# A change to a kernel

A Trainium2 kernel in Tile. Each change is traced through the code before it is run; then its result is given, and at the end why.

## The inputs

From the reference program:

~~~python
D_MODEL = 1024
BATCH = 1
SEQ = 512
DEPTH = 1
HG_HEADS = 4
HG_KDIM = 128
HG_VDIM = 128
HG_KWIDTH = HG_HEADS * HG_KDIM
HG_WIDTH = HG_HEADS * HG_VDIM
DA_HEADS = 4
DA_HEAD_DIM = 64
DA_WIDTH = DA_HEADS * 2 * DA_HEAD_DIM
MIX_WIDTH = HG_WIDTH + DA_WIDTH
IN_SIZES = (HG_KWIDTH, HG_KWIDTH, HG_WIDTH, HG_WIDTH, DA_WIDTH, DA_WIDTH, DA_WIDTH)
IN_WIDTH = sum(IN_SIZES)
D_FF = -(-8 * D_MODEL // (3 * 256)) * 256
CHUNK = 64
Q_BLOCK = 128
EPS = 1e-6
N_MOD = 6
HEAD_DIM = 64
NSA_HEADS = 8
NSA_KV_GROUPS = 2
NSA_REP = NSA_HEADS // NSA_KV_GROUPS
SB_HEADS = 8
CMP_BLOCK = 32
CMP_STRIDE = 16
CMP_HIDDEN = 2 * HEAD_DIM
SEL_BLOCK = 64
SEL_TOPK = 8
WINDOW = 512
SEL_Q_CHUNK = 64
D_FF_2 = -(-8 * D_MODEL // (3 * 256)) * 256
RMS_EPS = 1e-6
NEG_INF = -1e30
FORCE_PRIORITY = 1e4
ATTN_SCALE = 1.0 / math.sqrt(HEAD_DIM)
NSA_Q_DIM = NSA_HEADS * HEAD_DIM
NSA_KV_DIM = 6 * NSA_KV_GROUPS * HEAD_DIM
NSA_GATE_DIM = 3 * NSA_HEADS
SB_QKV_DIM = 3 * SB_HEADS * HEAD_DIM
def setup_inputs(seed=0):
    out = dict(first_inputs(seed))
    for name, value in second_inputs(seed + 1).items():
        if name != "x":
            out[name + "_2"] = value
    return out
def setup_inputs(seed=0):
    import zlib
    import numpy as np
    out = dict(_drawn_inputs(seed))
    spreads = {}
    factors = {'b_ada': 4.121,
     'norm1_w': 7.383,
     'hgrn_gnorm_w': 8.0,
     'diff_lambda_q1': 4.001,
     'diff_lambda_k1': 64.0,
     'diff_lambda_q2': 64.0,
     'diff_subln_w': 64.0,
     'norm2_w': 8.0,
     'cmp_pos_k_2': 200.0,
     'cmp_pos_v_2': 23.843,
     'diff_lambda_k2': 8.0}
    for name, (base, spread) in spreads.items():
        noise = np.random.default_rng([zlib.crc32(name.encode()), seed]).standard_normal(out[name].shape)
        drawn = base * np.exp(spread * noise) if base else spread * noise
        out[name] = __import__('jax').numpy.asarray(drawn.astype(out[name].dtype))
    for name, factor in factors.items():
        out[name] = (out[name] * factor).astype(out[name].dtype)
    return out
~~~

## The kernel

This version passes the check below. Parts that the changes do not touch are left out, as marked.

~~~python
from contextlib import ExitStack
import concourse.bass as bass
import concourse.tile as tile
from concourse import mybir
from concourse._compat import with_exitstack
F32 = mybir.dt.float32
F32R = mybir.dt.float32r
U8 = mybir.dt.uint8
I32 = mybir.dt.int32
AF = mybir.ActivationFunctionType
ALU = mybir.AluOpType
AX = mybir.AxisListType
P = 128
T = 512
KC = 8
NFF = 22
HFF = 11
EPS = 1e-6
NEG = -1e30
G_SLOTS = 48
HALF = (slice(0, 256), slice(256, 512))
LN_EXP = "natural_log_exp_and_others"
V_BADA1, V_BADA2 = 0, 48
# ... lines 24 to 29 left out
class Kern:
    def __init__(self, ctx, tc, d):
        self.tc, self.nc, self.d = tc, tc.nc, d
        e = ctx.enter_context
        self.cp = e(tc.tile_pool(name="cp", bufs=1))
        self.sm = e(tc.tile_pool(name="sm", bufs=24))
        self.wp = e(tc.tile_pool(name="wp", bufs=4))
# ... lines 37 to 39 left out
        self.ps = e(tc.tile_pool(name="ps", bufs=1, space=bass.MemoryType.PSUM))
# ... lines 41 to 52 left out
    def after(self, later, earlier):
        self.tc.add_manual_dep(later.ins, earlier.ins.name,
                               mybir.DependencyInfo(mybir.DependencyClass.NoSync, mybir.DependencyReason.DATA),
                               reason="table order")
    def act(self, out, in_, func, **kw):
        ins = self.nc.scalar.activation(out, in_, func, **kw)
        if func in self.TABLE:
            self.after(ins, self.table)
            self.acts.append(ins)
    def nm(self, s):
        self.uid += 1
        return f"{s}_{self.uid}"
    def g(self, dt=F32, s="g"):
        return self.gp.tile([P, T], dt, name=self.nm(s), tag="g")
    def psd(self):
        return self.ps.tile([P, T], F32, name=self.nm("pd"), tag="d", bufs=3)
    def pss(self):
        return self.ps.tile([P, T], F32, name=self.nm("psc"), tag="s", bufs=2)
    def pst(self):
        return self.ps.tile([P, T], F32, name=self.nm("pt"), tag="t", bufs=2)
    def pso(self):
        return self.ps.tile([P, T], F32, name=self.nm("po"), tag="o", bufs=1)
    def small(self, n, s="sm"):
        return self.sm.tile([P, n], F32, name=self.nm(s), tag=f"sm{n}")
    def tick(self, c):
        self.clk += c
        while self.pend and self.pend[0][0] <= self.clk:
            self.pend.pop(0)[1]()
    def later(self, delay, fn):
        self.pend.append((self.clk + delay, fn))
        self.pend.sort(key=lambda x: x[0])
    def flush(self):
# ... lines 85 to 117 stand in the diff
            tail = nxt()
        yield from tail
    def consts(self):
# ... lines 121 to 126 left out
        gp.affine_select(out=self.ident, in_=self.ident, pattern=[[-1, P]], compare_op=ALU.is_equal,
                         fill=0.0, base=0, channel_multiplier=1)
        self.ones = cp.tile([P, P], F32, name="ones")
        gp.memset(self.ones, 1.0)
    def consts_dist(self):
# ... lines 132 to 137 left out
        gp.affine_select(out=self.dist, in_=self.dist, pattern=[[-1, T]], compare_op=ALU.is_ge,
                         fill=1e33, base=384, channel_multiplier=1)
    def consts_hgrn(self, bp):
# ... lines 141 to 146 left out
        for h in (64, 32, 16, 8, 4, 2, 1):
            nb = P // (2 * h)
            m = self.ap.tile([P, P], F32, name=f"lmf{h}", tag="S")
# ... lines 150 to 152 left out
            gp.affine_select(out=mv, in_=mv, pattern=[[-2 * h, nb], [0, 2], [0, h]], compare_op=ALU.is_ge,
                             fill=0.0, base=0, channel_multiplier=1)
            gp.affine_select(out=mv, in_=mv, pattern=[[2 * h, nb], [0, 2], [0, h]], compare_op=ALU.is_ge,
                             fill=0.0, base=h - 1, channel_multiplier=-1)
# ... lines 157 to 162 left out
    def consts_stick(self, bp):
# ... lines 164 to 177 left out
        gp.affine_select(out=self.zmask, in_=self.zmask, pattern=[[1, P]], compare_op=ALU.is_gt,
                         fill=NEG, base=0, channel_multiplier=-1)
    def ada_begin(self, blk, bp):
# ... lines 181 to 186 left out
        self.mods[blk] = [self.cp.tile([P, 8], F32, name=f"mod{blk}_{w}") for w in range(6)]
# ... lines 188 to 205 left out
    def ada(self, n):
        for _ in range(n):
            next(self.adaq, None)
    def stat(self, acc, src, first, pool=True, scale=None):
        nc = self.nc
        kw = {} if scale is None else {"scale": scale}
# ... lines 212 to 230 stand in the diff
            self.nc.tensor.matmul(ps[:, c + i : c + i + 1], acc[:, i * P : (i + 1) * P], self.ones[:, 0:1],
                                  start=True, stop=True)
    def bcast(self, y, n):
# ... lines 234 to 241 left out
        R = self.g(s="R")[:, : n * P]
# ... lines 243 to 247 left out
        ps = self.pst()
        self.tok_sums(ps, 0, acc)
        return self.rstd_small(ps[:, 0:n], n, 1.0 / 1024.0)
    def rstd_small(self, sums, n, inv):
        m = self.small(n, "ms")
        self.nc.vector.tensor_scalar(m, sums, inv, EPS, op0=ALU.mult, op1=ALU.add)
        y = self.small(n, "rstd")
        self.rsqrt(y, m, n)
        return y
    def rstd2_a(self, acc, acc2):
        V = self.nc.vector
        n = acc.shape[1] // P
# ... lines 260 to 286 stand in the diff
        return [(self.g(F32R, "uh"), self.g(F32R, "ul")) for _ in range(KC)]
    def scale1(self, out, sc, vcol, k0, k1):
        self.nc.vector.scalar_tensor_tensor(out[:, k0:k1], sc[:, k0:k1], 1.0, self.vec[:, vcol + k0 : vcol + k1],
                                            op0=ALU.add, op1=ALU.mult)
    def load_w(self, src, n):
        nc = self.nc
        wf = self.wp.tile([P, 1024], F32, name=self.nm("wf"), tag="wf")
        nc.sync.dma_start(wf[:, :n], src)
        wh = self.wp.tile([P, 1024], F32R, name=self.nm("wh"), tag="wh")
        wl = self.wp.tile([P, 1024], F32R, name=self.nm("wl"), tag="wl")
# ... lines 297 to 299 left out
    def mm3(self, out, lh, ll, rh, rl, start, stop):
        mm = self.nc.tensor.matmul
        mm(out, lh, rh, start=start, stop=False)
        mm(out, lh, rl, start=False, stop=False)
        mm(out, ll, rh, start=False, stop=stop)
        c = 0.648 * rh.shape[1] / T
        self.tick(c)
        return c
    def load_t(self, srcs):
        w = []
        for src, n in srcs:
            wh, wl = self.load_w(src, n * P)
            for j in range(n):
                w.append((wh[:, j * P : (j + 1) * P], wl[:, j * P : (j + 1) * P]))
        return w
    def mm_t(self, ps, w, x, ts=slice(0, T)):
        for i, (wh, wl) in enumerate(w):
            yield self.mm3(ps[:, ts], wh, wl, x[i][0][:, ts], x[i][1][:, ts], i == 0, i == len(w) - 1)
    def seq(self, jobs):
        jobs = iter(jobs)
        nxt = next(jobs, None)
        w = None if nxt is None else self.load_t(nxt[0])
        while nxt is not None:
            cur, wc = nxt, w
            nxt = next(jobs, None)
            if nxt is not None:
                w = self.load_t(nxt[0])
            ps = self.psd()
            yield from self.mm_t(ps, wc, cur[1])
            cur[2](ps)
    def run(self, gen):
        for _ in gen:
            pass
# ... lines 333 to 358 stand in the diff
            self.nc.scalar.copy(o, ps)
        else:
            self.act(o, ps, AF.Copy, scale=scale)
# ... lines 362 to 368 stand in the diff
            self.residual(h[m], ps, gate[:, m : m + 1])
            stat(m, slice(0, T))
# ... lines 371 to 377 stand in the diff
                ps = self.psd()
# ... lines 379 to 386 stand in the diff
                              [self.psd, self.psd, self.psd, self.pss])
        assert not self.pend
        self.epoch("silu_and_others")
        for half in range(2):
            act, sgs = [], []
            def gated(p):
                sg = self.g(s="sg")
                self.act(sg, p, AF.Silu)
                sgs.append(sg)
            def upped(p):
                sg = sgs[-1]
                nc.vector.tensor_tensor(sg, sg, p, op=ALU.mult)
                act.append(self.split(sg))
                self.ada(per)
            f0 = half * HFF
            if half == 0:
                for i in range(2):
                    gated(ps[2 * i])
                    upped(ps[2 * i + 1])
                f0 = 2
            jobs = []
            for f in range(f0, (half + 1) * HFF):
                jobs += [([(gate[f], KC)], u, gated), ([(up[f], KC)], u, upped)]
            self.run(self.seq(jobs))
            def srcs(m):
                w = self.d[f"down{blk}"][m, half]
                return [(w[:, : 6 * P], 6), (w[:, 6 * P :], 5)]
            if half == 0:
                self.run(self.seq([(srcs(m), act, lambda p, m=m: self.residual(h[m], p, g2[:, m : m + 1]))
# ... lines 416 to 435 stand in the diff
        nc.vector.tensor_copy(kl[b : b + 64, :n], kl[a : a + 64, :n])
        return kh, kl
    def scores(self, ps, q, i, k, w):
# ... lines 439 to 441 left out
    def softmax_blk(self, pr, mn, rs, q, k, bias, i):
        nc = self.nc
        w = P * (i + 1)
        ps = self.pss()
        self.scores(ps[:, :w], q, i, k, w)
        sn = self.ap.tile([P, T], F32, name=self.nm("S"), tag="S")
        nc.vector.tensor_tensor_reduce(out=sn[:, :w], in0=ps[:, :w], in1=bias[:, T - w :], scale=-1.0, scalar=1e38,
                                       op0=ALU.add, op1=ALU.min, accum_out=mn[:, i : i + 1])
        self.act(pr[:, self.OFF[i] : self.OFF[i] + w], sn[:, :w], AF.Exp, bias=mn[:, i : i + 1],
                 scale=-1.0, accum_out=rs[:, i : i + 1])
    def prob(self):
        return self.ap.tile([P, 1280], F32, name=self.nm("P"), tag="P", bufs=5)
# ... lines 454 to 463 left out
    def blk(self, i):
# ... lines 465 to 467 left out
        ps = self.pst()
# ... lines 469 to 471 left out
        pt = self.ap.tile([P, T], F32, name=self.nm("PT"), tag="PT", bufs=4)
# ... lines 473 to 478 left out
        b = self.ap.tile([P, T], F32, name=self.nm("al"), tag="al")
        self.nc.gpsimd.tensor_scalar(b, self.dist, -slope, None, op0=ALU.mult)
        return b
    def head_norm(self, po, mul_col, extra, res, gate=None, wide=False):
        nc = self.nc
        V = nc.vector
# ... lines 485 to 487 left out
        on = self.ap.tile([P, T], F32, name=self.nm("on"), tag="PT", bufs=4)
# ... lines 489 to 502 left out
        if wide:
# ... lines 504 to 506 left out
            V.scalar_tensor_tensor(m, ss, 1.0 / P, c2, op0=ALU.mult, op1=ALU.add)
# ... lines 508 to 512 left out
            self.rsqrt(y, m, 4)
            V.tensor_tensor(y, y, c, op=ALU.mult)
        else:
# ... lines 516 to 522 stand in the diff
        o = self.g(s="oT")
        if gate is not None:
            V.scalar_tensor_tensor(o, pt, mul_col, gate, op0=ALU.mult, op1=ALU.mult)
# ... lines 526 to 533 stand in the diff
        def prep():
            k, b = f, logf
            V.tensor_scalar(k, f, -1.0, 1.0, op0=ALU.mult, op1=ALU.add)
            V.tensor_tensor_scan(b, self.rmask, logf, 0.0, op0=ALU.mult, op1=ALU.add)
            st["A"] = self.g(s="A")
            nc.gpsimd.memset(st["A"], 0.0)
        k, b = f, logf
        def merge(lhs, rhs, lv):
            A = st["A"]
            ps = self.pss()
            for c in range(4):
                s = slice(c * P, (c + 1) * P)
                nc.tensor.matmul(ps[:, s], lhs[:, s], rhs[:, s], start=True, stop=True)
            if lv:
                def view(t):
                    return t.rearrange("p (b x h) -> p b x h", x=2, h=lv)[:, :, 1, :]
                V.copy_predicated(view(A), view(self.lmask[lv]), view(ps))
# ... lines 551 to 556 stand in the diff
            ev, bv, kv, qv = view(e), view(b), view(k), view(q)
            nb = T // (2 * h)
            ref = bv[:, :, 0, h - 1 : h].broadcast_to([P, nb, h])
            nc.gpsimd.tensor_tensor(ev[:, :, 0, :], ref, bv[:, :, 0, :], op=ALU.subtract)
            nc.gpsimd.tensor_tensor(ev[:, :, 1, :], bv[:, :, 1, :], ref, op=ALU.subtract)
            self.act(e, e, AF.Exp)
            V.tensor_tensor(ev[:, :, 0, :], ev[:, :, 0, :], kv[:, :, 0, :], op=ALU.mult)
# ... lines 564 to 569 stand in the diff
            self.act(eb, b, AF.Exp)
            qb = st["qb"] = self.g(s="qb")
            V.tensor_tensor(qb, q, eb, op=ALU.mult)
            merge(k, q, 0)
            yield 0.9
            kd = st["kd"] = self.g(s="kd")
            b3 = b.rearrange("p (c t) -> p c t", t=P)
            for n, h in enumerate(lv):
# ... lines 578 to 586 left out
        def tail():
            A, eb, qb, kd = st["A"], st["eb"], st["qb"], st["kd"]
# ... lines 589 to 598 left out
            S = self.g(s="S")
            nc.scalar.copy(S[:, :P], pu[:, :P])
            for c in range(1, 3):
                V.scalar_tensor_tensor(S[:, c * P : (c + 1) * P], S[:, (c - 1) * P : c * P],
                                       eb[:, (c + 1) * P - 1 : (c + 1) * P], pu[:, c * P : (c + 1) * P],
                                       op0=ALU.mult, op1=ALU.add)
            yield 0.7
            po = self.pso()
            for c in range(4):
                s = slice(c * P, (c + 1) * P)
                nc.tensor.matmul(po[:, s], A[:, s], v[c][:, vs], start=True, stop=c == 0)
                if c:
# ... lines 611 to 617 stand in the diff
        b1 = ExitStack()
        bp = b1.enter_context(self.tc.tile_pool(name="b1", bufs=1))
        self.epoch("silu_and_others")
        ss = self.small(4, "ss0")
        for i in range(4):
            t = self.wp.tile([P, 1024], F32, name=self.nm("xn"), tag="wf")
# ... lines 624 to 629 left out
        R = self.bcast(y, 4)
        A1 = self.cp.tile([P, 8], F32, name="A1")
        sh1, sc1, g1, sh2, sc2, g2 = self.mods[0]
        u = self.new_u()
        pa = [self.psd() for _ in range(3)] + [self.pss() for _ in range(2)] + [self.pst(), self.pst(), self.pso()]
        for k in range(KC):
            x = self.g(s="x")
            nc.sync.dma_start(x, d["xT"][k])
            self.ada_tile(1, k)
            self.ada_bias(1, k, k + 1)
            self.scale1(A1, sc1, V_NORM1, k, k + 1)
# ... lines 641 to 647 stand in the diff
        lb = self.vec[:, V_LB : V_LB + 8]
        mx = self.small(4, "lbm")
        V.tensor_tensor(mx, lb[:, 0:4], lb[:, 4:8], op=ALU.max)
        ex = self.small(8, "lbe")
        V.tensor_tensor(ex.rearrange("p (a b) -> p a b", a=2), lb.rearrange("p (a b) -> p a b", a=2),
                        mx[:, None, :].broadcast_to([P, 2, 4]), op=ALU.subtract)
        self.act(ex, ex, AF.Exp)
        V.tensor_tensor(mx, ex[:, 0:4], ex[:, 4:8], op=ALU.add)
# ... lines 656 to 672 left out
        sig, sg = [], []
# ... lines 674 to 685 left out
        logf = []
        for j in range(4):
            t = self.g(s="lf")
            self.act(t, sig[j], AF.Ln)
            logf.append(t)
        self.epoch(LN_EXP)
        self.adaq = self.ada_queue([2, 4, 3])
        self.consts_hgrn(bp)
        self.consts_dist()
        vh, av = [None] * 4, [None] * 4
        mixD = []
        def ev(t, ps):
            vh[t] = self.evac(ps, s="vh")
# ... lines 699 to 730 stand in the diff
        A2 = self.cp.tile([P, 8], F32, name="A2")
        self.scale1(A2, sc2, V_NORM2, 0, KC)
        acc = self.g(s="acc")
        u = self.new_u()
        def stat(m, ts):
            self.stat(acc[:, ts], h[m][:, ts], m == 0)
        ys = {}
        def norm_a(th):
            ys[th] = self.rstd_a(acc[:, HALF[th]])
        def norm_b(th):
            ts = HALF[th]
            R = self.bcast(ys[th], 2)
            for k in range(KC):
                self.modulate(u[k][0][:, ts], u[k][1][:, ts], h[k][:, ts], k, R, A2, sh2)
        pairs = {}
        def da_tile(m):
            def f():
                if m % 2 == 0:
# ... lines 749 to 755 stand in the diff
            yield from self.ada_queue(range(6))
        self.adaq = adas()
        A1 = self.cp.tile([P, 8], F32, name="A1_2")
# ... lines 759 to 761 left out
        wf = self.vec[:, V_FIN1 : V_FIN1 + 8]
        def stat2(m, ts):
            self.stat(acc1[:, ts], h[m][:, ts], m == 0)
            self.stat(acc2[:, ts], h[m][:, ts], m == 0, scale=wf[:, m : m + 1])
        y2 = {}
        def norm2_a(th):
            if th == 0:
                self.ada(60)
                self.scale1(A1, self.mods[1][1], V_NMIX, 0, KC)
                V.tensor_tensor(A1, A1, wf, op=ALU.mult)
                u2.extend(self.new_u())
            y2[th] = self.rstd2_a(acc1[:, HALF[th]], acc2[:, HALF[th]])
        def norm2_b(th):
            ts = HALF[th]
            R12 = self.bcast(y2[th][1], 2)
            for k in range(KC):
                self.modulate(u2[k][0][:, ts], u2[k][1][:, ts], h[k][:, ts], k, R12, A1, self.mods[1][0])
# ... lines 779 to 785 stand in the diff
        nc = self.nc
        V = nc.vector
# ... lines 788 to 794 stand in the diff
                qs, kk = st["qk"][m]
                yield from self.softmax(qs, kk, st["bias"], pp)
            (p0, r0), (p1, r1) = pp
            V.tensor_tensor(r1, r1, nlam.broadcast_to([P, 4]), op=ALU.mult)
            for i in range(4):
                s = self.blk(i)
# ... lines 801 to 810 stand in the diff
            po = self.pso()
            for i in range(4):
                for jb in range(i + 1):
# ... lines 814 to 816 left out
            yield from self.head_norm(po, self.vec[:, V_SUB : V_SUB + 1], 1.0 - (0.8 - 0.6), res, wide=True)
        return prep, body, tail, lambda: len(ak) > j
    def stick_item(self, t, bq, bk, v, res):
        nc = self.nc
# ... lines 821 to 828 stand in the diff
            for s in range(2):
                ps = self.pss() if j % 2 else self.pst()
                st[j, s] = ps
                z = ps[:, :w]
                q, (kh, kl) = st["q"][s][:, j * P :], st["k"][s]
                nc.tensor.matmul(z, kh[:, j * P : (j + 1) * P], q, start=True, stop=False)
                nc.tensor.matmul(z, kl[:, j * P : (j + 1) * P], q, start=False, stop=True)
                V.tensor_tensor(ps[:, :P], ps[:, :P], self.zmask, op=ALU.add)
                a = self.ap.tile([P, T], F32, name=self.nm("st"), tag="S")
# ... lines 838 to 841 left out
                hi, lo = st["sp"][s]
# ... lines 843 to 889 left out
        def tail():
# ... lines 891 to 895 left out
    def block2(self, h, u):
        nc, d = self.nc, self.d
        V = nc.vector
        b2 = ExitStack()
        bp = b2.enter_context(self.tc.tile_pool(name="b2", bufs=1))
        sh1, sc1, g1, sh2, sc2, g2 = self.mods[1]
        self.consts_stick(bp)
        bv, vv = [None] * 4, [None] * 4
        gt = bp.tile([P, 96], F32, name="gt")
        def ev(t, ps):
            bv[t] = self.evac(ps, s="bv")
        def ev2(t, ps):
# ... lines 908 to 914 stand in the diff
        for k in range(KC):
            nc.sync.dma_start(hd[k], h[k])
        bq, bk, ob, oa, kv, qa = [], [], [], [], [], []
# ... lines 918 to 924 stand in the diff
                nc.sync.dma_start(md[m], t)
# ... lines 926 to 939 stand in the diff
            nc.sync.dma_start(t, hd[k])
            h.append(t)
        ob = [self.split(t) for t in ob]
        self.epoch("sigmoid_and_others")
        tb, y = [], []
        def gate(m):
# ... lines 946 to 949 left out
        def done_b(m):
            def done(ps):
                t = gate(8 + m)
                V.tensor_tensor(t, t, ps, op=ALU.mult)
                tb.append(t)
            return done
        def done_a(m):
            def done(ps):
                t = gate(m)
                V.tensor_tensor(t, t, ps, op=ALU.mult)
                V.tensor_tensor(t, t, tb[m], op=ALU.add)
                y.append(self.split(t))
            return done
        self.run(self.seq([([(d["wpab"][m][:, 4 * P :], 4)], ob, done_b(m)) for m in range(KC)]))
        oa = [self.split(t) for t in oa]
# ... lines 965 to 970 left out
        def stat(m, ts):
            self.stat(acc[:, ts], h[m][:, ts], m == 0)
        ys = {}
        def norm_a(th):
            ys[th] = self.rstd_a(acc[:, HALF[th]])
        def norm_b(th):
            ts = HALF[th]
            R = self.bcast(ys[th], 2)
            for k in range(KC):
                self.modulate(u[k][0][:, ts], u[k][1][:, ts], h[k][:, ts], k, R, A2, sh2)
        self.out_proj([lambda m=m: self.load_t([(d["wout2"][m], KC)]) for m in range(KC)], 5, y, h, g1, stat, norm_a,
                      norm_b)
        acc2 = self.g(s="acc")
        def stat2(m, ts):
            self.stat(acc2[:, ts], h[m][:, ts], m == 0)
        def norm2_a(th):
            ys[th] = self.rstd_a(acc2[:, HALF[th]])
        def norm2_b(th):
            ts = HALF[th]
            R = self.bcast(ys[th], 2)
            for k in range(KC):
                V.scalar_tensor_tensor(h[k][:, ts], h[k][:, ts], self.vec[:, V_FIN2 + k : V_FIN2 + k + 1], R,
# ... lines 993 to 999 stand in the diff
        nc = self.nc
        V = nc.vector
        n = x.shape[1]
        t = self.ap.tile([P, P], F32, name=self.nm("sx"), tag="hx")[:, :n]
        self.act(t, x, AF.Abs)
        self.act(t, t, AF.Exp, scale=-1.0)
        V.tensor_scalar(y, x, 0.0, None, op0=ALU.min)
        self.act(y, y, AF.Exp)
        V.tensor_scalar(t, t, 1.0, None, op0=ALU.add)
        V.reciprocal(t, t)
        V.tensor_tensor(y, y, t, op=ALU.mult)
    def compress_item(self, bp, kv):
        nc, d = self.nc, self.d
        V = nc.vector
        st = {"kk": [], "w1": [], "hg": []}
        self.cmp = st
        def prep():
# ... lines 1017 to 1031 left out
        def body():
# ... lines 1033 to 1063 left out
        def tail():
# ... lines 1065 to 1085 left out
            yield 0.5
        return prep, body, tail, lambda: len(kv) > 1
    def nsa(self, bp, kv, qa, vv, gt, oa):
# ... lines 1089 to 1096 stand in the diff
        prob, bias, pos = {}, {}, {}
        def stage_a(n):
            r, cls = units[n]
            if cls == 0:
                bias[r] = [self.alibi(2.0 ** (-(4.0 * g + r + 1))) for g in range(2)]
            pp = []
            for g in range(2):
                yield from self.softmax(qs[r][g], kss[cls][g], bias[r][g], pp)
# ... lines 1105 to 1138 left out
        def both(x, y, lead=0):
            for _ in range(lead):
                yield next(x)
            while True:
                a, b = next(x, None), next(y, None)
                if a is None and b is None:
                    return
                if a is not None:
                    yield a
                if b is not None:
# ... lines 1149 to 1155 stand in the diff
        pct = []
        yield from both(stage_a(1), self.cmp_probs(bp, qs, kcs, gt, pct))
        for n in range(8):
            yield from both(stage_b(n), stage_a(n + 2) if n + 2 < 8 else iter(()), 5)
    def cmp_probs(self, bp, qs, kcs, gt, pct):
        nc = self.nc
        V = nc.vector
# ... lines 1163 to 1177 left out
        for g in range(2):
            bias = self.g(s="cb")
# ... lines 1180 to 1218 left out
def _layout(inp):
    import numpy as np
    a = {n: np.asarray(v) for n, v in inp.items()}
    def colt(w):
        kk, m = w.shape
        return np.ascontiguousarray(
            w.reshape(kk // P, P, m // P, P).transpose(2, 1, 0, 3).reshape(m // P, P, kk))
# ... lines 1226 to 1243 left out
    o["lamv"] = np.concatenate([a["diff_lambda_q1"], a["diff_lambda_k1"], a["diff_lambda_q2"], a["diff_lambda_k2"]], 1)
    w = a["w_in"][0]
    hq, hf, hi, hg, aq, ak, av = [w[:, 512 * i : 512 * (i + 1)] for i in range(7)]
    o["w1s"] = np.ascontiguousarray(np.concatenate([hf, hg], 1).reshape(KC, P, 1024))
    o["w1t"] = colt(np.concatenate([hq, aq, ak], 1))
    o["w1n"] = np.stack([natt(hi), natt(av)])
    wo = colt(a["w_out"][0]).reshape(4, 2, P, 2, 512)
    o["wout1"] = np.ascontiguousarray(wo.transpose(3, 0, 2, 1, 4).reshape(2, 4, P, 1024))
    for b, s in ((1, ""), (2, "_2")):
        o[f"gate{b}"] = colt(a["w_ffn_gate" + s][0])
        o[f"up{b}"] = colt(a["w_ffn_up" + s][0])
        dn = colt(a["w_ffn_down" + s][0])
        o[f"down{b}"] = np.ascontiguousarray(dn.reshape(KC, P, 2, HFF * P).transpose(0, 2, 1, 3))
    w = a["w_in_2"][0]
    qa = w[:, :512].reshape(1024, 2, 4, 64).transpose(0, 2, 1, 3).reshape(1024, 512)
    kv = w[:, 512:1280].reshape(1024, 6, 128)
    sb = w[:, 1304:2840].reshape(1024, 3, 512)
    o["w2t"] = colt(np.concatenate(
        [sb[:, 0], sb[:, 1], qa, kv[:, 0], kv[:, 1], kv[:, 2], kv[:, 4], w[:, 2840:]], 1))
    o["w2n"] = natt(sb[:, 2])
    o["w2v"] = natt(np.concatenate([kv[:, 3], kv[:, 5], w[:, 1280:1304]], 1))
    pa = a["w_proj_a_2"][0].reshape(2, 4, 64, 1024).transpose(1, 0, 2, 3).reshape(512, 1024)
    o["wpab"] = colt(np.concatenate([pa, a["w_proj_b_2"][0]], 0))
    o["wout2"] = colt(a["w_out_2"][0])
# ... lines 1268 to 1287 left out
~~~

## The check

Each version is built for the chip and then run in the instruction-level simulator with its race detector on. The run must end, and the outputs must be finite and agree with the reference within bounds. A version can fail by a data race, a semaphore race, a deadlock, NaN or inf, wrong values, a read of memory that it has not written, or a refusal by the build. The simulator fills memory that was never written with NaN and refuses most reads of bytes that still belong to an earlier tile. Tile gives a tile its slot at its first write; tiles of one tag take their slots in the order in which the code first writes them, while other ready work may be reordered; a deadlock over slots is found when the kernel is built. The race detector takes semaphore waits and drains, with what follows from them, as order. Queue order serves between TensorE's matmuls and transposes, except in the row-tile case below; on another engine it does not order a compute instruction's write after an earlier compute instruction's read, whatever the distance. It also counts as data races, when nothing orders them, two engines on one PSUM bank and 32-partition quadrant, reads included; two matmuls from different row tiles of one tiling mode into one bank and quadrant; and two Pool instructions in which different Q7 cores both read or both write the same 16 partitions, the cores being counted from each operand's start partition. A wait on an engine's compute instruction covers its earlier compute instructions. Most reads of SBUF or PSUM bytes last written under another tensor's name are refused, padding included.

## Change 1, to the kernel above

~~~diff
--- before.py
+++ after.py
@@ -85,33 +85,41 @@
         while self.pend:
             self.pend.pop(0)[1]()
     @staticmethod
-    def weave(main, total_main, fill, total_fill):
-        dm = df = 0.0
+    def weave(main, fill, ratio):
+        due = 0.0
         for c in main:
-            dm += c
-            while df * total_main < dm * total_fill:
+            due = min(due + (c * ratio if c >= 0 else -c), 8.0)
+            while due > 0:
                 f = next(fill, None)
-                if f is None:
-                    df = 1e9
+                if not f:
                     break
-                df += f
-        for _ in fill:
-            pass
+                due -= f
+        for f in fill:
+            assert f
     @staticmethod
-    def pipeline(items):
+    def pipeline(items, ratio):
         items = list(items)
         items[0][0]()
         tail = iter(())
         for n, (_, body, nxt, _) in enumerate(items):
             pend = items[n + 1] if n + 1 < len(items) else None
+            hold = 0.0
             for c in body():
                 if pend and pend[3]():
                     pend[0]()
                     pend = None
                 yield c
-                t = next(tail, None)
-                if t is not None:
-                    yield t
+                hold -= c * (1 + ratio) if c >= 0 else -c
+                if hold <= 0:
+                    t = next(tail, None)
+                    if t is None:
+                        hold = 1e9
+                    elif t < 0:
+                        hold = -t
+                    else:
+                        yield t
+            if 0 < hold < 1e8:
+                yield -hold
             yield from tail
             if pend:
                 pend[0]()
@@ -212,19 +220,17 @@
         if first:
             self.act(acc, src, AF.Square, **kw)
             return
-        sq = self.g(s="sq")
-        sq = sq[:, : src.shape[1]]
+        sq = self.ap.tile([P, T], F32, name=self.nm("sq"), tag="S")[:, : src.shape[1]]
         self.act(sq, src, AF.Square, **kw)
         (nc.gpsimd if pool else nc.vector).tensor_tensor(acc, acc, sq, op=ALU.add)
     def rsqrt(self, y, m, n):
-        nc = self.nc
+        V = self.nc.vector
         t = self.small(n, "rs")
         self.act(t, m, AF.Ln)
         self.act(y, t, AF.Exp, scale=-0.5)
-        nc.vector.tensor_tensor(t, y, y, op=ALU.mult)
-        nc.vector.tensor_tensor(t, t, m, op=ALU.mult)
-        nc.vector.tensor_scalar(t, t, -0.5, 1.5, op0=ALU.mult, op1=ALU.add)
-        nc.vector.tensor_tensor(y, y, t, op=ALU.mult)
+        V.scalar_tensor_tensor(t, y, -0.5, y, op0=ALU.mult, op1=ALU.mult)
+        V.tensor_tensor(t, t, m, op=ALU.mult)
+        V.scalar_tensor_tensor(y, t, 1.5, y, op0=ALU.add, op1=ALU.mult)
     def tok_sums(self, ps, c, acc):
         n = acc.shape[1] // P
         for i in range(n):
@@ -260,27 +266,24 @@
         ps = self.pst()
         self.tok_sums(ps, 0, acc)
         self.tok_sums(ps, n, acc2)
-        y1 = self.rstd_small(ps[:, 0:n], n, 1.0 / 1024.0)
-        m2 = self.small(n, "ms2")
-        V.tensor_tensor(m2, y1, y1, op=ALU.mult)
-        V.tensor_tensor(m2, m2, ps[:, n : 2 * n], op=ALU.mult)
-        y2 = self.rstd_small(m2, n, 1.0 / 1024.0)
-        V.tensor_tensor(y2, y2, y1, op=ALU.mult)
-        return y1, y2
+        m = self.small(2 * n, "ms2")
+        V.tensor_scalar(m, ps[:, 0 : 2 * n], 1.0 / 1024.0, None, op0=ALU.mult)
+        V.tensor_scalar(m[:, 0:n], m[:, 0:n], EPS, None, op0=ALU.add)
+        V.scalar_tensor_tensor(m[:, n : 2 * n], m[:, 0:n], EPS, m[:, n : 2 * n], op0=ALU.mult, op1=ALU.add)
+        y = self.small(2 * n, "rstd2")
+        self.rsqrt(y, m, 2 * n)
+        return y[:, 0:n], y[:, n : 2 * n]
     def split(self, src):
         nc = self.nc
         hi, lo = self.g(F32R, "hi"), self.g(F32R, "lo")
         nc.scalar.copy(hi, src)
         nc.vector.tensor_tensor(lo, src, hi, op=ALU.subtract)
         return hi, lo
-    def modulate(self, hi, lo, h, k, R, A, sh, act=False):
-        nc = self.nc
-        xn = self.g(s="xn")[:, : h.shape[1]]
+    def modulate(self, hi, lo, h, k, R, A, sh):
+        nc = self.nc
+        xn = self.ap.tile([P, T], F32, name=self.nm("xn"), tag="PT", bufs=4)[:, : h.shape[1]]
         nc.vector.tensor_tensor(xn, h, R, op=ALU.mult)
-        if act:
-            self.act(xn, xn, AF.Identity, scale=A[:, k : k + 1], bias=sh[:, k : k + 1])
-        else:
-            nc.vector.tensor_scalar(xn, xn, A[:, k : k + 1], sh[:, k : k + 1], op0=ALU.mult, op1=ALU.add)
+        self.act(xn, xn, AF.Identity, scale=A[:, k : k + 1], bias=sh[:, k : k + 1])
         nc.scalar.copy(hi, xn)
         nc.vector.tensor_tensor(lo, xn, hi, op=ALU.subtract)
     def new_u(self):
@@ -333,26 +336,29 @@
     def proj_halves(self, tiles, x, pss):
         ws = [self.load_t(s) for s in tiles]
         ps = [f() for f in pss]
-        for th in range(2):
-            for w, p in zip(ws, ps):
-                self.run(self.mm_t(p, w, x, HALF[th]))
+        for ts in HALF:
+            for k in range(KC):
+                for (wh, wl), p in zip([w[k] for w in ws], ps):
+                    self.mm3(p[:, ts], wh, wl, x[k][0][:, ts], x[k][1][:, ts], k == 0, k == KC - 1)
         return ps
-    def proj_n(self, srcs, x, ncol, evac):
+    def proj_n(self, srcs, x, ncol, evac, pss=None):
         ws = [self.load_w(s, 2 * ncol) for s in srcs]
-        for t in range(4):
-            ps = self.psd()
-            ts = slice(t * P, (t + 1) * P)
+        for ts in [(t,) for t in range(4)] if pss is None else [(0, 1), (2, 3)]:
+            ps = [(self.psd if pss is None else pss[t])() for t in ts]
             for k in range(KC):
                 wh, wl = ws[k // 2]
                 c = slice((k % 2) * ncol, (k % 2 + 1) * ncol)
-                out = ps[:, :ncol]
-                mm = self.nc.tensor.matmul
-                mm(out, x[k][0][:, ts], wh[:, c], start=k == 0, stop=False)
-                mm(out, x[k][0][:, ts], wl[:, c], start=False, stop=False)
-                mm(out, x[k][1][:, ts], wh[:, c], start=False, stop=k == KC - 1)
-                self.tick(0.648 * ncol / T)
-                yield 0.648 * ncol / T
-            evac(t, ps)
+                for t, p in zip(ts, ps):
+                    xh, xl = (z[:, t * P : (t + 1) * P] for z in x[k])
+                    out = p[:, :ncol]
+                    mm = self.nc.tensor.matmul
+                    mm(out, xh, wh[:, c], start=k == 0, stop=False)
+                    mm(out, xh, wl[:, c], start=False, stop=False)
+                    mm(out, xl, wh[:, c], start=False, stop=k == KC - 1)
+                    self.tick(0.648 * ncol / T)
+                    yield 0.648 * ncol / T
+            for t, p in zip(ts, ps):
+                evac(t, p)
     def evac(self, ps, scale=None, dt=F32, s="ev"):
         o = self.g(dt, s)
         if scale is None:
@@ -362,7 +368,7 @@
         return o
     def residual(self, h, ps, gcol):
         self.nc.vector.scalar_tensor_tensor(h, ps, gcol, h, op0=ALU.mult, op1=ALU.add)
-    def out_proj(self, tiles, nfull, x, h, gate, stat, norm_a, norm_b):
+    def out_proj(self, tiles, nfull, x, h, gate, stat, norm_a, norm_b, wait=(2.2, 3.0)):
         for m in range(nfull):
             ps = self.psd()
             self.run(self.mm_t(ps, tiles[m](), x))
@@ -371,7 +377,7 @@
         ws = [tiles[m]() for m in range(nfull, KC)]
         def first(th):
             norm_a(th)
-            self.later(3.2, lambda: norm_b(th))
+            self.later(wait[1], lambda: norm_b(th))
         for th in range(2):
             ts = HALF[th]
             for m in range(nfull, KC):
@@ -379,8 +385,8 @@
                 self.run(self.mm_t(ps, ws[m - nfull], x, ts))
                 self.residual(h[m][:, ts], ps[:, ts], gate[:, m : m + 1])
                 stat(m, ts)
-            self.later(2.0, lambda th=th: first(th))
-    def ffn(self, h, u, blk, g2, per, stat, norm_a, norm_b):
+            self.later(wait[0], lambda th=th: first(th))
+    def ffn(self, h, u, blk, g2, per, stat, norm_a, norm_b, wait):
         nc = self.nc
         gate, up = self.d[f"gate{blk}"], self.d[f"up{blk}"]
         ps = self.proj_halves([[(gate[0], KC)], [(up[0], KC)], [(gate[1], KC)], [(up[1], KC)]], u,
@@ -416,20 +422,41 @@
                                    for m in range(KC)]))
             else:
                 self.epoch(LN_EXP)
-                self.out_proj([lambda m=m: self.load_t(srcs(m)) for m in range(KC)], 6, act, h, g2, stat, norm_a, norm_b)
+                self.out_proj([lambda m=m: self.load_t(srcs(m)) for m in range(KC)], 5, act, h, g2, stat, norm_a, norm_b, wait)
     OFF = [0, 128, 384, 768]
-    def stack_q(self, src, half):
-        nc = self.nc
-        a, b = 64 * half, 64 - 64 * half
+    def pair(self, lst, scale=None):
+        nc = self.nc
+        def done(ps):
+            hi, lo = self.g(F32R, "qh"), self.g(F32R, "ql")
+            self.act(hi, ps, AF.Copy, scale=scale or 1.0)
+            nc.vector.scalar_tensor_tensor(lo, ps, scale or 1.0, hi, op0=ALU.mult, op1=ALU.subtract)
+            lst.append((hi, lo))
+        return done
+    def move(self, out, in_):
+        self.nc.sync.dma_start(out.bitcast(F32), in_.bitcast(F32))
+    def stack_q(self, t):
+        hi, lo = t
         q = self.g(F32R, "qs")
-        nc.scalar.copy(q[a : a + 64], src[a : a + 64])
-        nc.vector.tensor_tensor(q[b : b + 64], src[a : a + 64], q[a : a + 64], op=ALU.subtract)
-        return q
-    def stack_k(self, src, half, new=None):
+        dma = self.move
+        dma(q[64:], hi[64:])
+        dma(q[:64], lo[64:])
+        dma(hi[64:], lo[:64])
+        return hi, q
+    def stack_ks(self, t):
+        dma = self.move
+        both = []
+        for x in t:
+            y = self.g(F32R, "ks")
+            dma(y[64:], x[64:])
+            dma(y[:64], x[64:])
+            dma(x[64:], x[:64])
+            both.append((x, y))
+        return list(zip(*both))
+    def stack_k(self, src, half, new):
         nc = self.nc
         a, b = 64 * half, 64 - 64 * half
         n = src.shape[1]
-        kh, kl = new or (self.g(F32R, "kh"), self.g(F32R, "kl"))
+        kh, kl = new
         nc.scalar.copy(kh[a : a + 64, :n], src[a : a + 64])
         nc.vector.tensor_tensor(kl[a : a + 64, :n], src[a : a + 64], kh[a : a + 64, :n], op=ALU.subtract)
         nc.scalar.copy(kh[b : b + 64, :n], src[a : a + 64])
@@ -516,7 +543,7 @@
             V.tensor_scalar(m, ss, 1.0 / P, EPS, op0=ALU.mult, op1=ALU.add)
             self.rsqrt(y, m, 4)
         V.tensor_tensor(on3, p3, y[:, :, None].broadcast_to([P, 4, P]), op=ALU.mult)
-        yield 3.0
+        yield -8.0 if wide else -5.5
         pt = self.pst()
         for i in range(4):
             nc.tensor.transpose(pt[:, i * P : (i + 1) * P], on[:, i * P : (i + 1) * P], self.ident)
@@ -526,8 +553,8 @@
         else:
             V.tensor_scalar(o, pt, mul_col, extra, op0=ALU.mult, op1=ALU.mult)
         res.append(self.split(o))
-        yield 1.5
-    def hgrn_item(self, hd, q, f, logf, v, sg, res):
+        yield 0.44
+    def hgrn_item(self, hd, hq, f, logf, v, sg, res):
         nc = self.nc
         V = nc.vector
         st = {}
@@ -551,6 +578,7 @@
             else:
                 V.copy_predicated(A, self.lmask[lv], ps)
         def level(h):
+            q = hq[hd]
             e = self.g(s="e")
             def view(t):
                 return t.rearrange("p (b x h) -> p b x h", x=2, h=h)
@@ -564,6 +592,7 @@
             V.tensor_tensor(ev[:, :, 1, :], ev[:, :, 1, :], qv[:, :, 1, :], op=ALU.mult)
             return e
         def body():
+            q = hq[hd]
             lv = [64, 32, 16, 8, 4, 2, 1]
             es = [level(h) for h in lv[:2]]
             eb = st["eb"] = self.g(s="eb")
@@ -611,7 +640,7 @@
                     nc.tensor.matmul(po[:, s], qb[:, s], S[:, (c - 1) * P : c * P], start=False, stop=True)
             yield 1.5
             yield from self.head_norm(po, self.vec[:, V_GN : V_GN + 1], None, res, gate=sg)
-        return prep, body, tail, lambda: True
+        return prep, body, tail, lambda: len(hq) > hd
     def block1(self):
         nc, d = self.nc, self.d
         V = nc.vector
@@ -641,7 +670,7 @@
             self.ada_tile(0, k)
             self.ada_bias(0, k, k + 1)
             wh, wl = self.load_w(d["w1s"][k], 1024)
-            self.modulate(u[k][0], u[k][1], x, k, R, A1, sh1, act=True)
+            self.modulate(u[k][0], u[k][1], x, k, R, A1, sh1)
             for j in range(8):
                 s = slice(j * P, (j + 1) * P)
                 self.mm3(pa[j], wh[:, s], wl[:, s], u[k][0], u[k][1], k == 0, k == KC - 1)
@@ -699,32 +728,34 @@
         def ev2(t, ps):
             av[t] = self.evac(ps, s="av")
         for n, _ in enumerate(self.proj_n([d["w1n"][0, i] for i in range(4)], u, T, ev)):
-            if n % 4 == 0:
+            if n % 2 == 0:
                 self.ada(1)
-        hq, mixT, aq, ak = [], [], [], []
+        hq, mixT, aq, ak, h = [], [], [], [], []
         def to(lst, **kw):
             return lambda ps: lst.append(self.evac(ps, **kw))
-        for n, _ in enumerate(self.seq([([(d["w1t"][j], KC)], u, to(hq, s="hq")) for j in range(4)])):
-            if n % 4 == 0:
-                self.ada(1)
-        for n, _ in enumerate(self.proj_n([d["w1n"][1, i] for i in range(4)], u, T, ev2)):
-            if n % 4 == 0:
-                self.ada(1)
-        heads = [self.hgrn_item(j, hq[j], sig[j], logf[j], vh, sg[j], mixT) for j in range(4)]
+        def hqs(j):
+            return [([(d["w1t"][j], KC)], u, to(hq, s="hq"))]
+        def aqk(j):
+            return [([(d["w1t"][4 + j], KC)], u, self.pair(aq, 0.125)), ([(d["w1t"][8 + j], KC)], u, self.pair(ak))]
+        self.run(self.seq(hqs(0)))
+        def fill():
+            yield from self.seq(hqs(1) + hqs(2) + aqk(0))
+            yield from self.proj_n([d["w1n"][1, i] for i in range(4)], u, T, ev2)
+            for n, c in enumerate(self.seq(hqs(3) + aqk(1) + aqk(2) + aqk(3))):
+                if n % 6 == 0:
+                    self.ada(1)
+                yield c
+            while len(mixT) < 4:
+                yield 0
+            for k in range(KC):
+                t = self.g(s="x")
+                nc.sync.dma_start(t, d["xT"][k])
+                h.append(t)
+            yield from self.seq([([(d["wout1"][0, m // 2][:, (m % 2) * 512 : (m % 2) * 512 + 512], 4)], mixT,
+                                  lambda p, m=m: self.residual(h[m], p, g1[:, m : m + 1])) for m in range(KC)])
+        heads = [self.hgrn_item(j, hq, sig[j], logf[j], vh, sg[j], mixT) for j in range(4)]
         diffs = [self.diff_item(j, aq, ak, av, nlam, mixD) for j in range(4)]
-        jobs = []
-        for j in range(4):
-            jobs += [([(d["w1t"][4 + j], KC)], u, to(aq, scale=0.125, s="aq")),
-                     ([(d["w1t"][8 + j], KC)], u, to(ak, s="ak"))]
-        self.weave(self.pipeline([heads[0], heads[1], diffs[0], heads[2], heads[3]]), 72.0, self.seq(jobs), 41.5)
-        h = []
-        for k in range(KC):
-            t = self.g(s="x")
-            nc.sync.dma_start(t, d["xT"][k])
-            h.append(t)
-        jobs = [([(d["wout1"][0, m // 2][:, (m % 2) * 512 : (m % 2) * 512 + 512], 4)], mixT,
-                 lambda p, m=m: self.residual(h[m], p, g1[:, m : m + 1])) for m in range(KC)]
-        self.weave(self.pipeline(diffs[1:]), 33.0, self.seq(jobs), 20.8)
+        self.weave(self.pipeline(heads[:3] + [diffs[0], heads[3]] + diffs[1:], 1.5), fill(), 1.5)
         b1.close()
         b1 = ExitStack()
         bp = b1.enter_context(self.tc.tile_pool(name="b1f", bufs=1))
@@ -749,7 +780,7 @@
                     pairs[m // 2] = self.load_t([(d["wout1"][1, m // 2], 8)])
                 return pairs[m // 2][(m % 2) * 4 : (m % 2) * 4 + 4]
             return f
-        self.out_proj([da_tile(m) for m in range(KC)], 2, mixD, h, g1, stat, norm_a, norm_b)
+        self.out_proj([da_tile(m) for m in range(KC)], 0, mixD, h, g1, stat, norm_a, norm_b)
         def adas():
             yield from self.ada_queue([5])
             self.ada_begin(1, bp)
@@ -779,7 +810,7 @@
             R1 = self.bcast(y2[th][0], 2)
             for k in range(KC):
                 V.scalar_tensor_tensor(h[k][:, ts], h[k][:, ts], wf[:, k : k + 1], R1, op0=ALU.mult, op1=ALU.mult)
-        self.ffn(h, u, 1, g2, 3, stat2, norm2_a, norm2_b)
+        self.ffn(h, u, 1, g2, 3, stat2, norm2_a, norm2_b, (3.2, 3.4))
         b1.close()
         return h, u2
     def diff_item(self, j, aq, ak, v, nlam, res):
@@ -788,7 +819,7 @@
         st = {}
         def prep():
             st["bias"] = self.alibi(2.0 ** (-2.0 * (j + 1)))
-            st["qk"] = [(self.stack_q(aq[j], m), self.stack_k(ak[j], m)) for m in range(2)]
+            st["qk"] = list(zip(self.stack_q(aq[j]), self.stack_ks(ak[j])))
         def body():
             pp = []
             for m in range(2):
@@ -801,10 +832,10 @@
                 self.act(p1[:, s], p1[:, s], AF.Copy, scale=r1[:, i : i + 1])
                 V.scalar_tensor_tensor(p0[:, s], p0[:, s], r0[:, i : i + 1], p1[:, s], op0=ALU.mult, op1=ALU.add)
             st["p"] = p0
-            yield 3.0
         def tail():
             p0 = st["p"]
             pt = []
+            yield -5.0
             for jb in range(4):
                 pt.append(self.transposed(p0, jb))
                 yield 0.11 * (4 - jb)
@@ -821,8 +852,8 @@
         V = nc.vector
         st = {}
         def prep():
-            st["q"] = [self.stack_q(bq[t], s) for s in range(2)]
-            st["k"] = [self.stack_k(bk[t], s) for s in range(2)]
+            st["q"] = self.stack_q(bq[t])
+            st["k"] = self.stack_ks(bk[t])
         def zs(j):
             w = T - j * P
             off = self.OFF[3 - j]
@@ -908,7 +939,7 @@
             vv[t] = bp.tile([P, 256], F32, name=f"vv{t}")
             nc.scalar.copy(vv[t], ps[:, :256])
             nc.scalar.copy(gt[:, 24 * t : 24 * t + 24], ps[:, 256:280])
-        self.run(self.proj_n([d["w2n"][i] for i in range(4)], u, T, ev))
+        self.run(self.proj_n([d["w2n"][i] for i in range(4)], u, T, ev, [self.psd, self.psd, self.psd, self.pss]))
         assert not self.pend
         hd = self.dp.tile([KC, P, T], F32, name="hd")
         md = self.dp.tile([16, P, T], F32, name="md")
@@ -918,7 +949,7 @@
         def to(lst, **kw):
             return lambda ps: lst.append(self.evac(ps, **kw))
         def sbqk(j):
-            return [([(d["w2t"][j], KC)], u, to(bq, scale=0.125, s="bq")), ([(d["w2t"][4 + j], KC)], u, to(bk, s="bk"))]
+            return [([(d["w2t"][j], KC)], u, self.pair(bq, 0.125)), ([(d["w2t"][4 + j], KC)], u, self.pair(bk))]
         def merge(m):
             def done(ps):
                 t = self.evac(ps, s="mg")
@@ -926,14 +957,14 @@
             return ([(d["w2t"][16 + m], KC)], u, done)
         self.run(self.seq(sbqk(0)))
         def fill1():
-            kvs = [([(d["w2t"][12 + j], KC)], u, to(kv, s="kv")) for j in range(4)]
+            kvs = [([(d["w2t"][12 + j], KC)], u, to(kv, s="kv") if j < 2 else self.pair(kv)) for j in range(4)]
             yield from self.seq(sbqk(1) + kvs[:2] + sbqk(2) + sbqk(3) + kvs[2:])
             yield from self.proj_n([d["w2v"][i] for i in range(4)], u, 280, ev2)
-            yield from self.seq([([(d["w2t"][8 + j], KC)], u, to(qa, scale=0.125, s="qa")) for j in range(4)])
+            yield from self.seq([([(d["w2t"][8 + j], KC)], u, self.pair(qa, 0.125)) for j in range(4)])
         sb = [self.stick_item(t, bq, bk, bv, ob) for t in range(4)]
         cmp = self.compress_item(bp, kv)
-        self.weave(self.pipeline([sb[0], sb[1], cmp, sb[2], sb[3]]), 60.0, fill1(), 84.2)
-        self.weave(self.nsa(bp, kv, qa, vv, gt, oa), 76.0, self.seq([merge(m) for m in range(16)]), 83.0)
+        self.weave(self.pipeline([sb[0], sb[1], cmp, sb[2], sb[3]], 1.4), fill1(), 1.4)
+        self.weave(self.nsa(bp, kv, qa, vv, gt, oa), self.seq([merge(m) for m in range(16)]), 1.1)
         h = []
         for k in range(KC):
             t = self.g(s="h")
@@ -993,7 +1024,7 @@
                                        op0=ALU.mult, op1=ALU.mult)
                 nc.sync.dma_start(d["out"][k][:, ts], h[k][:, ts])
         self.adaq = iter(())
-        self.ffn(h, u, 2, g2, 0, stat2, norm2_a, norm2_b)
+        self.ffn(h, u, 2, g2, 0, stat2, norm2_a, norm2_b, (2.2, 3.0))
         self.flush()
         b2.close()
     def sigmoid_exp(self, y, x):
@@ -1089,8 +1120,8 @@
         nc, d = self.nc, self.d
         V = nc.vector
         vcp = self.cmp["vcp"]
-        kss = [[self.stack_k(t, g) for g in range(2)] for t in kv[2:]]
-        qs = {0: [self.stack_q(qa[0], g) for g in range(2)]}
+        kss = [self.stack_ks(t) for t in kv[2:]]
+        qs = {0: self.stack_q(qa[0])}
         self.sigmoid_exp(gt, gt)
         gt3 = gt.rearrange("p (t h c) -> p t h c", h=8, c=3)
         units = [(r, cls) for r in range(4) for cls in range(2)]
@@ -1149,7 +1180,7 @@
                     yield b
         yield from stage_a(0)
         for r in range(1, 4):
-            qs[r] = [self.stack_q(qa[r], g) for g in range(2)]
+            qs[r] = self.stack_q(qa[r])
         kcs = [self.stack_k(self.cmp["kct"], g, [bp.tile([P, 32], F32R, name=f"kc{x}{g}") for x in "hl"])
                for g in range(2)]
         yield 2.0
~~~

### Trace

1. The hunks in order.
 - `weave`/`pipeline`: ratio-driven filling, with negative yields meaning a hold.
 - `stat`: `sq` moves from tag "g" to `ap` tag "S".
 - `rsqrt`: two fused ops replace three.
 - `rstd2_a`: one 2n-wide rsqrt, tags sm4.
 - `modulate`: `xn` moves to tag "PT"; always ScalarE Identity.
 - `proj_halves`, `proj_n`: k-outer order over several PSUM tiles.
 - `out_proj`, `ffn`: wait tuples, nfull 5 instead of 6.
 - `pair`, `move`, `stack_q`, `stack_ks`: hi/lo split, then DMA between partition halves.
 - `head_norm`: hold yields. `hgrn_item`: `hq` becomes a list.
 - `block1`: fill generator. `diff_item`, `stick_item`, `block2`, `nsa`: use the new stacks.

2. `weave`. A main yield c gives `due = min(due + (c * ratio if c >= 0 else -c), 8.0)`. The fill is drawn until due ≤ 0; `if not f: break` handles both None and 0. At the end `for f in fill: assert f` drains. A zero from `while len(mixT) < 4: yield 0` in that drain would trip the assert. By then main has run every head's tail, and each `head_norm` does `res.append(self.split(o))`, so mixT holds 4. Closed.

3. `weave` needs the fill to reach what main needs. Heads[0] uses `hq[0]`, written by `self.run(self.seq(hqs(0)))`. `pipeline` calls `pend[0]()` during a body when `pend[3]()` holds, or after the tail regardless. Heads[1].body indexes `hq[1]` at emission, so an IndexError is possible if fill lags. Estimate: `seq` cost per job is KC × 0.648 = 5.2, and the evacuation callback runs when the generator is next resumed. For hq[1], 5.2 plus one step is needed during heads[0].body. That body yields 0.9, then per-level yields in omitted lines; the old main total was 72 for four heads, one diff, roughly 14 a head, of which the tail printed gives 0.7 + 1.5 + 3.0 + 1.5. A body near 8 times 1.5 gives about 12, at least two jobs. Then the end-of-body hold for items[0] has no tail: `hold` starts 0, `t is None` sets 1e9, so no extra. hq[2] needs 10.4 in total, by the end of heads[1] body: about 24 plus 5.5. diffs[0] needs aq[0], ak[0] (20.7 total) after heads[2].body, about 36 plus holds. v `av` adds 20.7 (41.5 total), needed by diffs[0].tail, which runs inside heads[3].body after a hold of 5. hq[3] needs 46.7 before heads[3].body.

4. Does fill reach 46.7 by then? Main through heads[0..2] bodies and tails plus diffs[0].body: old total 72 covered 4 heads and one diff. With diff total near 72/… each of 3 diffs took 33/3 = 11, so heads were about 15 each. Bodies and tails of three heads and a diff body: about 45 − 13 (old 3.0 yield now a hold, old 1.5 now 0.44) + 6 ≈ 38, times 1.5 ≈ 57, plus holds 3 × up to 5.5. This exceeds 46.7, approximate because the level yields are left out. The failure would be a Python IndexError while tracing, which a run attempt reveals at once. The prior constants look tuned to it.

5. `pipeline` hold arithmetic. With `yield -5.5` the tail stops until `hold -= c * (1 + ratio)` brings it to ≤ 0; body c negative: `-c` subtracted. Precedence: `hold -= (c*(1+ratio) if c >= 0 else -c)`. Good. When tail is None hold becomes 1e9, subtracting small values keeps it above 1e8, so no stray hold. After the body `yield from tail` passes negatives to `weave`, which accepts them. Closed. In `compress_item`, `sb` and `nsa`, bodies yield positive amounts or `both` forwards; `both` is only used on `softmax`/stage values, whose `is None` tests are unaffected.

6. `diff_item.body` no longer ends in a yield, but contains `yield from self.softmax`, so remains a generator. `st["p"] = p0` is set when the body finishes, before `tail()` is called. Closed.

7. `rsqrt`: t = (y·−0.5)·y = −0.5y²; t·m; y = (t+1.5)·y. Identical Newton step. `rstd2_a`: m1 = s1/1024 + EPS. Old m2 = y1²·s2/1024 + EPS and result y2·y1 = rsqrt((s2/1024)/m1 + EPS)/sqrt(m1) = rsqrt(s2/1024 + EPS·m1). New second half is m1·EPS + s2/1024, equal. In-place m reads are plain elementwise at the same addresses. Small tile width 4: `small(4)`, tag sm4, pool bufs=24. The returned views of `y` live into norm2_b and a later R1; far fewer than 24 sm4 allocations fit between, with th 0 and th 1 giving 3 tiles each. Tag reuse is in order.

8. `modulate`: AF.Identity with per-partition scale and bias: it was used already with act=True. Is Identity in a set that is active in out_proj? Filler functions are in every set, as the Trainium skill's ScalarE page says cheap functions appear in each. Tag "PT" has 4 bufs and `xn` is released at the lo subtraction; no PT tile held across stalls it: `pt` lists in diffs keep up to 4 until matmuls. norm_b runs from `tick` during out_proj or the `proj_halves` or `proj_n` after it, after diffs finished. In block1's first use, `ap` exists from __init__ region (left out), with width [P, T] equal. `sq` at tag "S": same [P, T], freed after the add. Closed.

9. `proj_halves`: for each half, k outer, four banks interleaved. Each `p` has start at k == 0 for columns HALF[0], then start again for HALF[1] of the same bank. The second `first_mm` clears the bank's bits, but half 0 is complete by then. Order among four tiles is per bank, so groups never share a bank. But `mm3` ticks, and `tick` may run norm_b for th = 1 whose writes to `u[..][:, 256:512]` must be emitted before matmuls reading them.

10. That timing is the question: are half-1 writes of u emitted before half-1 reads? After out_proj, pend holds `first(1)` at +wait[0], then norm_b at +wait[1] more. The half-0 norm must be emitted before the first mm3 in proj_halves. In out_proj, tail jobs per half: block 1's first call has nfull = 0, so eight tiles per half, each 4 k × 0.324 = 1.3, giving 10.4 per half. first(0) runs 2.2 into half 1, norm_b(0) at 5.2, before 10.4. first(1) is at 2.2 after the end, norm_b(1) at 5.2. proj_halves half 0 spans 8 × 4 × 0.324 = 10.4. So norm_b(1) is emitted before half 1 starts. For ffn calls: 3 tiles × 11 × 0.324 = 10.7 per half; waits 3.2 + 3.4 = 6.6 < 10.7. Closed.

11. For block 2 after ffn(1): `proj_n` with `(0,1),(2,3)` reads u2. norm2_b(1) is due 6.6 after. The first pair (t = 0, 1) spans 2 × 8 × 0.648 = 10.4, reading tokens 0–255. Tokens 256–511 come after 6.6. Before the call, `consts_stick` emits no matmul known. In the old order each t took 5.2, two making 10.4 too. norm2_b touches R1 after u2, all emitted in one call. Then `assert not self.pend` holds. block2's out_proj(5, y): half is 3 × 8 × 0.324 = 7.8; default 5.2 < 7.8, and proj_halves 10.4. Final ffn: 10.7 > 5.2; `flush` ends it. All closed.

12. PSUM slots. proj_n with psd, psd and psd, pss: 3 "d" and one "s". norm2_a uses `pst`; `bcast` uses omitted lines, likely pst. No cycle: the evac of pair 0 comes before any fourth psd.
 out_proj with nfull = 0: `ws` holds 8 `tiles[m]()` weight loads at once. `da_tile` loads pairs: 4 load_t of 8·P columns, each one wh and one wl. Pool wp has bufs=4, tags "wf", "wh", "wl". So four wh, four wl, exactly 4 slots. No further load until these are read in half 1. proj_halves then loads four weights, which wait for release after emission of all matmuls; order is fine. nfull = 5 in ffn: 3 tiles × 2 loads (6P and 5P) = 6 load_w, against 4 slots of wh.

13. Is that a deadlock? Six wh tiles are all first written before the half-0 matmuls in code order; tile 5's write needs tile 1's release, which needs its half-1 matmuls. Half-1 matmul for tile m = 5 comes after half-0 matmul for m = 7, which reads load 6 (wh slots 5, 6). That would be a cycle on the in-order TensorE with bufs=4. The `ffn` line reads `for m in range(KC)], 5, act, ...`, and `ws = [tiles[m]() for m in range(nfull, KC)]` runs for m = 5, 6, 7. `srcs(m)` returns two sources, (6P) and (5P), so `load_w` is called 6 times. `self.wp` has `bufs=4` and the tags "wh", "wl" carry no override.

14. Can reordering escape it? Loads 1–4 serve m = 5 and 6; loads 5, 6 serve m = 7. Load 5's wh takes load 1's slot, released only by m = 5's last reader, in half 1. That matmul writes a fresh `ps` (the line taking it is left out, but the loop prints one `ps` per m and ts); with tag "d" its first write must follow m = 7's half-0 first write. That write is in a matmul reading load 5. The cycle is: load 5 → m5 half 1 → m7 half 0 → load 5. The old 6 gave 2 × 2 = 4 loads, exactly the slots. The wout2 call (5, one source each) needs 3, and the nfull = 0 call needs 4; both fit.

15. Remaining places. `stack_q`: `q[64:]←hi[64:]` and `q[:64]←lo[64:]` precede `hi[64:]←lo[:64]`, giving (hi0, lo0) and (lo1, hi1). `stack_ks` gives (k0, k0) and (k1, k1); x[64:] is overwritten after being read. The sums match the old stacking. `move` bitcasts both sides to F32, so HWDGE needs no cast. `pair` reads PSUM once per instruction.

16. Ranking: the six-load weight set in `ffn`'s final `out_proj` blocks on every schedule and is found at build. The fill lag of step 3 is only an estimate. The forecast is a deadlock over "wh"/"wl" slots.

Verdict before the run: it deadlocks (chance of passing: 6 in 100).

### Result

The version deadlocked.

~~~text
DeadlockException: Deadlock detected!
Tile al_1575_8316 (needed by I-8317, InstTensorScalarPtr from kernel.py::507) is waiting for a slot of tag 'al' of pool 'ap' (bufs=2); all of that tag's slots are held by al_1476_7831, al_1477_7833.
Tile wh_1115_5708 (needed by I-5710, InstTensorCopy from kernel.py::300) is waiting for a slot of tag 'wh' of pool 'wp' (bufs=4); all of that tag's slots are held by wh_1103_5684, wh_1106_5690, wh_1109_5696, wh_1112_5702.
Tile wf_1178_6091 (needed by I-6092, InstDMACopy from kernel.py::297) is waiting for a slot of tag 'wf' of pool 'wp' (bufs=4); all of that tag's slots are held by wf_1114_5706, wf_1117_5712, wf_1172_6079, wf_1175_6085.
If the tiles on a line above must be live at the same time, raise bufs= for their tag or give some of them another tag.
  line 1314, in kernel: with _tile.TileContext(nc) as tc:
~~~

## Trying a fix

Steps 13 and 14 found this fault: `wh_1115_5708` is load 5, and the four holders of tag 'wh' (bufs=4) are loads 1 to 4 for m = 5 and 6. The waits on 'wf' and 'al' likely follow. Restoring `nfull` 6 needs no more SBUF.

~~~diff
--- before.py
+++ after.py
@@ -423,5 +423,5 @@
             else:
                 self.epoch(LN_EXP)
-                self.out_proj([lambda m=m: self.load_t(srcs(m)) for m in range(KC)], 5, act, h, g2, stat, norm_a, norm_b, wait)
+                self.out_proj([lambda m=m: self.load_t(srcs(m)) for m in range(KC)], 6, act, h, g2, stat, norm_a, norm_b, wait)
     OFF = [0, 128, 384, 768]
     def pair(self, lst, scale=None):
~~~

Two held tiles need four loads, exactly the four slots. Each half shrinks to 22 ticks of 0.324, 7.13 in all. Waits 3.2 and 3.4 round up to 11 ticks after 10, 6.80, so `norm2_b(0)` still comes before `proj_n`. The other `out_proj` calls hold four and three loads. Block 2's new 'g' tiles and DMA moves lie behind the deadlock and may hide a second fault, but a pass is likelier. Chance of passing: 77 in 100.

The patched version passed the check.

The run confirms that four held loads leave no slot cycle and that no second fault that the check finds lay behind; it was not run on a chip. The patch cures the fault for the check by taking back one number: `ffn` holds two tiles across the halves again, not three, so that part of the change is given up. "likely follow" was a guess for 'wf' and 'al'; neither wait came back. No other printed `out_proj` call exceeds four loads.

## Why change 1 failed

The deciding rule is Tile's: a slot returns only after its tile's last access, here a `wh` tile's last reader, and tiles of one tag take slots in the order of their first writes. So every load held across both halves needs a `wh` slot of its own.

On a chip. The build stops while the instructions are being ordered, so no program exists and nothing reaches a chip.

The trace in hindsight. Steps 12 to 14 decided it.

Step 14 is false in "the line taking it is left out": `ps = self.psd()` stands printed in the kernel, at that place in `out_proj`. Step 5 is false in saying that `both` is only used on softmax and stage values: `self.cmp_probs` is passed to it too, and its yields, like those of the `compress_item` and `stick_item` bodies, are in left-out lines.

Steps 3 and 4 rest on guessed yields in left-out lines. Both builds got as far as ordering instructions, so no IndexError arose while the kernel was traced, which settles the fill-lag doubt. Step 8's slot release for tags "PT" and "S" rests partly on left-out lines; the patched version built without a deadlock over them. Its outputs agreed with the reference within bounds, which covers steps 7 and 15 as part of the whole, not alone. In step 10, the `ffn` half of 10.7 becomes 7.1 in the patched version, still above 6.6.

To carry over. When a change raises how many weight tiles are held across two passes, count `load_w` calls rather than output tiles, and compare them with the tag's `bufs`, since a tile loaded from two sources takes two slots.
